# A change to a kernel

A Trainium2 kernel in Tile. Each change is traced through the code before it is run; then its result is given, and at the end why.

## The inputs

From the reference program:

~~~python
D_MODEL = 1024
BATCH = 1
SEQ = 1024
DEPTH = 1
N_META = 16
CONF_DIM = D_MODEL
CONF_KERNEL = 31
SSM_EXPAND = 2
D_INNER = SSM_EXPAND * D_MODEL
SSM_HEADDIM = 64
SSM_HEADS = D_INNER // SSM_HEADDIM
SSM_GROUPS = 4
HEADS_PER_GROUP = SSM_HEADS // SSM_GROUPS
D_STATE = 128
SSM_CONV = 7
CHUNK = 128
META_PAD = CHUNK - N_META
XBC_DIM = D_INNER + 2 * SSM_GROUPS * D_STATE
D_FF = -(-8 * D_MODEL // (3 * 256)) * 256
IN_SPLITS = (CONF_DIM, CONF_DIM, D_INNER, D_INNER, SSM_GROUPS * D_STATE, SSM_GROUPS * D_STATE,
             SSM_HEADS, SSM_HEADS, D_MODEL, D_MODEL)
IN_DIM = sum(IN_SPLITS)
EPS = 1e-6
kernel_name = "gated_conformer_bissd_hybrid_block"
_first_inputs = setup_inputs
_narrow_inputs = setup_inputs
~~~

The reference program's inputs, by name, type and shape:

~~~text
x: float32 [1, 1024, 1024]
meta_tokens: float32 [16, 1024]
norm_mix: float32 [1, 1024]
w_in: float32 [1, 1024, 9280]
conv_dw_w: float32 [1, 31, 1024]
conv_dw_b: float32 [1, 1024]
conv_ln_g: float32 [1, 1024]
conv_ln_b: float32 [1, 1024]
conv_out_w: float32 [1, 1024, 1024]
ssm_conv_w: float32 [1, 7, 3072]
ssm_conv_b: float32 [1, 3072]
dt_bias_f: float32 [1, 32]
dt_bias_b: float32 [1, 32]
a_log_f: float32 [1, 32]
a_log_b: float32 [1, 32]
ssm_d: float32 [1, 32]
ssm_norm_w: float32 [1, 2048]
ssm_out_w: float32 [1, 2048, 1024]
w_o: float32 [1, 1024, 1024]
norm_ffn: float32 [1, 1024]
w_gate: float32 [1, 1024, 2816]
w_up: float32 [1, 1024, 2816]
w_down: float32 [1, 2816, 1024]
norm_final: float32 [1024]
~~~

## The kernel

This version passes the check below.

~~~python
from contextlib import ExitStack
from itertools import cycle
import concourse.bass as bass
import concourse.tile as tile
from concourse import mybir
from concourse._compat import with_exitstack
F32 = mybir.dt.float32
F32R = mybir.dt.float32r
AF = mybir.ActivationFunctionType
ALU = mybir.AluOpType
PSUM = bass.MemoryType.PSUM
DRAM = bass.MemoryType.DRAM
P = 128
D = 1024
KC = D // P
T = 1024
NM = 16
TT = T + NM
NTT = T // P
NCH = NTT + 1
DI = 2048
G = 4
HG = 8
HD = 64
CG = HG * HD
NH = G * HG
FF = 2816
NFF = FF // P
KCONF = 31
KSSM = 7
NPC = 6
HDN = 0
DCN = 3
PARTS = (2, 5)
SEQ = "LsDbS0NO5t3e4Pb7eT1VCeM62b"
BGW = (0.15, 0.46, 0.29, 0.58, 1.05, 0.14, 0.62, 0.01)
BG0, BGI = 1.1, 4
ENG = dict(xw="g", xd="v", yy="g", ysz="v", sd="g")
BUFS = dict(xw=4, cc=3, vt=2, s_bl=2, gg=4, e=2, xt=2, btf=5)
LOA, LOB, LOC, LOD = "gg", "vv", "gv", "gv"
EPS = 1e-6
O_VAL, O_GATE, O_Z, O_XS, O_B, O_C, O_DT, O_GC, O_GS = 0, 1024, 2048, 4096, 6144, 6656, 7168, 7232, 8256
CH3 = ((0, 352), (352, 352), (704, 336))
HALF = ((0, 512), (512, 512))
def chunk_span(c):
    return (0, NM) if c == 0 else (NM + (c - 1) * P, P)
@with_exitstack
def tile_hybrid_block(
    ctx: ExitStack,
    tc: tile.TileContext,
    x, meta_tokens, norm_mix, w_in, conv_dw_w, conv_dw_b, conv_ln_g, conv_ln_b, conv_out_w,
    ssm_conv_w, ssm_conv_b, dt_bias_f, dt_bias_b, a_log_f, a_log_b, ssm_d, ssm_norm_w, ssm_out_w,
    w_o, norm_ffn, w_gate, w_up, w_down, norm_final, out,
):
    nc = tc.nc
    strict = [False]
    def follow(ins, last):
        if strict[0] and last[0] is not None:
            tc.add_manual_dep(ins.ins, last[0].ins.name,
                              mybir.DependencyInfo(mybir.DependencyClass.NoSync, mybir.DependencyReason.DATA),
                              reason="order")
        last[0] = ins
        return ins
    class InOrder:
        def __init__(self, eng):
            self.eng, self.last = eng, [None]
        def __getattr__(self, name):
            op = getattr(self.eng, name)
            return lambda *a, **k: follow(op(*a, **k), self.last)
    V, S, GP, PE, SP = nc.vector, InOrder(nc.scalar), nc.gpsimd, nc.tensor, nc.sync
    x = x[0]
    out = out[0]
    dram = ctx.enter_context(tc.tile_pool(name="dram", bufs=1, space=DRAM))
    const = ctx.enter_context(tc.tile_pool(name="const", bufs=1))
    wts = ctx.enter_context(tc.tile_pool(name="wts", bufs=2))
    lead = ctx.enter_context(tc.tile_pool(name="lead", bufs=1, side="right"))
    lead.tile([P, 8], F32, name="lead")
    small = ctx.enter_context(tc.tile_pool(name="small", bufs=4))
    d_x = [dram.tile([P, 4, TT], F32, name=f"d_x{g}") for g in range(G)]
    d_b = [dram.tile([P, TT], F32, name=f"d_b{g}") for g in range(G)]
    d_c = [dram.tile([P, TT], F32, name=f"d_c{g}") for g in range(G)]
    d_xt = [dram.tile([NCH, P, CG], F32, name=f"d_xt{g}") for g in range(G)]
    d_bt = [dram.tile([NCH, P, P], F32, name=f"d_bt{g}") for g in range(G)]
    d_sb = [dram.tile([NCH, P, CG], F32, name=f"d_sb{g}") for g in range(G)]
    d_sz = [dram.tile([NTT, P, CG], F32, name=f"d_sz{g}") for g in range(G)]
    d_vn = [dram.tile([P, 4, T], F32, name=f"d_vn{g}") for g in range(G)]
    d_gc = dram.tile([KC, P, T], F32, name="d_gc")
    d_gs = dram.tile([KC, P, T], F32, name="d_gs")
    d_cs = dram.tile([P, T], F32, name="d_cs")
    d_p = dram.tile([KC, P, T], F32, name="d_p")
    d_a = dram.tile([KC, P, T], F32, name="d_a")
    ones = const.tile([P, P], F32, name="ones")
    GP.memset(ones, 1.0)
    nhalf = const.tile([P, 16], F32, name="nhalf")
    GP.memset(nhalf, -0.5)
    ident = const.tile([P, P], F32, name="ident")
    m_le = const.tile([P, P], F32R, name="m_le")
    m_ge = const.tile([P, P], F32R, name="m_ge")
    ones_r = const.tile([P, P], F32R, name="ones_r")
    GP.memset(ones_r.bitcast(F32), 1.0)
    u_gt = const.tile([P, P], F32R, name="u_gt")
    u_lt = const.tile([P, P], F32R, name="u_lt")
    def mask(dst, src, mult, step, op):
        GP.affine_select(out=dst, in_=src, pattern=[[step, P]], compare_op=op, fill=0.0, base=0,
                         channel_multiplier=mult)
    mask(ident, ones, 1, -1, ALU.is_equal)
    mask(m_le, ones, -1, 1, ALU.is_ge)
    mask(m_ge, ones, 1, -1, ALU.is_ge)
    mask(u_gt, ones, 1, -1, ALU.is_gt)
    mask(u_lt, ones, -1, 1, ALU.is_gt)
    def rstd_of(dst, ss, n, scale):
        GP.tensor_scalar(out=dst, in0=ss, scalar1=scale, scalar2=EPS, op0=ALU.mult, op1=ALU.add)
        GP.tensor_tensor(out=dst, in0=dst, in1=nhalf[:n, : dst.shape[-1]], op=ALU.pow)
    plan = []
    ready = []
    unsplit = []
    def load_w(view, lo):
        a, b = view.shape[1], view.shape[2]
        wh = wts.tile([P, 2048], F32R, name="wh", tag="wh")
        wl = wts.tile([P, 2048], F32R, name="wl", tag="wl")
        h3 = wh[:, : a * b].rearrange("p (a b) -> p a b", b=b)
        l3 = wl[:, : a * b].rearrange("p (a b) -> p a b", b=b)
        st = a // 2
        for i in range(2):
            raw = wts.tile([P, 1024], F32, name="wraw", tag="wraw", bufs=2)
            r3 = raw[:, : st * b].rearrange("p (a b) -> p a b", b=b)
            SP.dma_start(out=r3, in_=view[:, i * st:(i + 1) * st, :])
            def split_w(r3=r3, sl=slice(i * st, (i + 1) * st), eng=V if lo[i] == "v" else GP):
                S.copy(out=h3[:, sl], in_=r3)
                eng.tensor_tensor(out=l3[:, sl], in0=r3, in1=h3[:, sl].bitcast(F32), op=ALU.subtract)
            if strict[0]:
                unsplit.append([3 + 2 * i, split_w])
            else:
                split_w()
        return h3, l3
    def split_due(n):
        for e_ in unsplit:
            e_[0] -= n
        while unsplit and unsplit[0][0] <= 0:
            unsplit.pop(0)[1]()
    def next_w(key):
        split_due(1000)
        while plan and len(ready) < 2:
            k, view, lo = plan.pop(0)
            ready.append((k, load_w(view, lo)))
        k, w = ready.pop(0)
        assert k == key, (k, key)
        return w
    def wview(w, c0, n):
        return w[:, c0:c0 + n].rearrange("(k p) n -> p k n", p=P)
    w_in0 = w_in[0]
    def add_plan(key, w, c0, lo, n=256):
        plan.append((key, wview(w, c0, n), lo))
    add_plan("dt", w_in0, O_DT, "gg", P)
    add_plan("z0", w_in0, O_Z, "gg")
    add_plan("z1", w_in0, O_Z + 256, "gg")
    AP = [(k.rstrip("0123456789"), int(k[-1])) for k in
          "g0 v0 z2 g1 x0 v1 z3 g2 bc0 v2 z4 g3 x1 v3 z5 bc1 x2 z6 x3 x4 bc2 x5 bc3 x6 x7 z7".split()]
    for k, i in AP:
        add_plan(f"{k}{i}", w_in0, {"g": O_GATE, "v": O_VAL, "bc": (O_B, O_C)[i % 2], "x": O_XS, "z": O_Z}[k]
                 + 256 * (i // 2 if k == "bc" else i), LOA)
    BGP = [(k, i) for i in range(4) for k in ("gc", "gs")]
    for k, i in BGP:
        add_plan(f"{k}{i}", w_in0, {"z": O_Z, "gc": O_GC, "gs": O_GS}[k] + 256 * i, LOB)
    for nm, w in (("s0", ssm_out_w[0][0:1024]), ("s1", ssm_out_w[0][1024:2048]), ("c", conv_out_w[0]), ("o", w_o[0])):
        for i in range(4):
            add_plan(f"{nm}{i}", w, 256 * i, LOB if nm == "s0" else LOC)
    def plan_down(i):
        plan.append((f"wd{i}", w_down[0][256 * i:256 * i + 256, :].rearrange("(k p) n -> p k n", p=P), LOD))
    for i in range(NFF // 2):
        add_plan(f"wg{i}", w_gate[0], 256 * i, LOD)
        add_plan(f"wu{i}", w_up[0], 256 * i, LOD)
        if i:
            plan_down(i - 1)
    plan_down(NFF // 2 - 1)
    last_mm = [None]
    def matmul(out_, **kw):
        follow(PE.matmul(out_, **kw), last_mm)
    def transpose(out_, in_, ident_):
        follow(PE.transpose(out_, in_, ident_), last_mm)
    def mm3_parts(ps, wh, wl, oph, opl, parts):
        K = len(wh)
        for k in range(K):
            for i, (a, b) in enumerate(((wh[k], oph[k]), (wh[k], opl[k]), (wl[k], oph[k]))):
                matmul(ps, lhsT=a, rhs=b, start=(k == 0 and i == 0), stop=(k == K - 1 and i == 2))
            if k + 1 in parts:
                yield
    def mm3(*args):
        for _ in mm3_parts(*args, ()):
            pass
    NPR = 80
    pr = const.tile([P, NPR + 248 + 168], F32, name="pr")
    R_NM, R_NF, R_CB, R_LG, R_LB, R_SB, R_SN = 0, 8, 16, 24, 32, 40, 64
    R_CW, R_SW = NPR, NPR + 248
    dch = const.tile([P, 16], F32, name="dch")
    dtb = const.tile([2 * NH, 16], F32, name="dtb")[:, 0:1]
    psA_ctx = ExitStack()
    psA = psA_ctx.enter_context(tc.tile_pool(name="psA", bufs=1, space=PSUM))
    ps_now = [psA, dict(mm=6, tp=2)]
    def ps_mm():
        return ps_now[0].tile([P, 512], F32, name="mm", tag="mm", bufs=ps_now[1]["mm"])
    def ps_tp():
        return ps_now[0].tile([P, 512], F32, name="tp", tag="tp", bufs=ps_now[1]["tp"])
    def prm(r, i):
        return pr[:, r + i:r + i + 1]
    sc_ctx = ExitStack()
    sc = sc_ctx.enter_context(tc.tile_pool(name="ssd_const", bufs=1))
    hn_ctx = ExitStack()
    hnp = hn_ctx.enter_context(tc.tile_pool(name="hn", bufs=1, side="right"))
    hnh = [hnp.tile([P, TT], F32R, name=f"hnh{k}") for k in range(KC)]
    hnl = [hnp.tile([P, TT], F32R, name=f"hnl{k}") for k in range(KC)]
    def rms_stat(junk, src, n):
        ss = small.tile([P, 1], F32, name="ss")
        rs = small.tile([P, 1], F32, name="rs")
        S.activation(out=junk[:n], in_=src[:n], func=AF.Square, accum_out=ss[:n])
        rstd_of(rs[:n], ss[:n], n, 1.0 / D)
        return rs
    def rms_rows(dst, src, n):
        rs = rms_stat(dst, src, n)
        V.tensor_scalar(out=dst[:n], in0=src[:n], scalar1=rs[:n], scalar2=None, op0=ALU.mult)
    def proj(wh, wl, j, spans, ps_of=None):
        for t0, n in spans:
            ps = (ps_of or ps_mm)()
            yield from mm3_parts(ps[:, :n], [wh[:, k, j * P:(j + 1) * P] for k in range(KC)],
                                 [wl[:, k, j * P:(j + 1) * P] for k in range(KC)],
                                 [h[:, t0:t0 + n] for h in hnh], [h[:, t0:t0 + n] for h in hnl],
                                 PARTS if ps_of else ())
            yield t0, n, ps
    def z_block(b, pool, ps_of, pool_w=2):
        wh, wl = next_w(f"z{b}")
        for i in range(NTT):
            ps = ps_of()
            sl = slice(NM + i * P, NM + (i + 1) * P)
            for k in range(KC):
                for q_, (a, bb) in enumerate(((hnh[k], wh), (hnh[k], wl), (hnl[k], wh))):
                    PE.matmul(ps[:, :256], lhsT=a[:, sl], rhs=bb[:, k, :], start=(k == 0 and q_ == 0),
                              stop=(k == KC - 1 and q_ == 2))
            zt = pool.tile([P, 512], F32, name="w512", tag="w512", bufs=pool_w)[:, :256]
            S.activation(out=zt, in_=ps[:, :256], func=AF.Silu)
            S.dma_start(out=d_sz[b // 2][i, :, (b % 2) * 256:(b % 2 + 1) * 256], in_=zt)
            yield
    run = lambda gen: [None for _ in gen]
    dt = sc.tile([P, NCH, 2 * NH], F32, name="dt")
    adh = sc.tile([P, NCH, 2 * NH], F32R, name="adh")
    adl = sc.tile([P, NCH, 2 * NH], F32R, name="adl")
    ea = sc.tile([P, NCH, 2 * NH], F32, name="ea")
    wd = sc.tile([P, NCH, 2 * NH], F32, name="wd")
    dec = sc.tile([P, NCH, 2 * NH], F32, name="dec")
    F_, B_ = slice(0, NH), slice(NH, 2 * NH)
    dp_ctx = ExitStack()
    dp = dp_ctx.enter_context(tc.tile_pool(name="dtp", bufs=1))
    u = dp.tile([2 * NH, TT], F32, name="u")
    def dt_chain():
        adt = dp.tile([P, NCH, 2 * NH], F32, name="adt")
        al = dp.tile([P, 2 * NH], F32, name="al")
        SP.dma_start(out=al[:, F_], in_=a_log_f[0:1, :].broadcast_to([P, NH]))
        SP.dma_start(out=al[:, B_], in_=a_log_b[0:1, :].broadcast_to([P, NH]))
        S.activation(out=al, in_=al, func=AF.Exp)
        raw = dp.tile([P, NCH, 2 * NH], F32, name="raw")
        GP.memset(raw, 0.0)
        GP.memset(adt, 0.0)
        for grp in ((0,), tuple(range(1, 9))):
            ps = ps_tp()
            for i, c in enumerate(grp):
                t0, n = chunk_span(c)
                PE.transpose(ps[:n, i * 64:(i + 1) * 64], u[:, t0:t0 + n], ident[:64, :64])
            n = chunk_span(grp[0])[1]
            V.tensor_copy(out=raw[:n, grp[0]:grp[-1] + 1].rearrange("p c h -> p (c h)"), in_=ps[:n, :64 * len(grp)])
        q = dp.tile([P, NCH, 2 * NH], F32, name="q")
        z = dp.tile([P, NCH, 2 * NH], F32, name="zz")
        z2 = dp.tile([P, NCH, 2 * NH], F32, name="z2")
        V.scalar_tensor_tensor(out=q, in0=raw, scalar=-1.0, in1=raw, op0=ALU.mult, op1=ALU.max)
        S.activation(out=q, in_=q, func=AF.Exp, scale=-1.0)
        V.tensor_scalar(out=z, in0=q, scalar1=2.0, scalar2=None, op0=ALU.add)
        V.reciprocal(out=z, in_=z)
        V.tensor_tensor(out=z, in0=z, in1=q, op=ALU.mult)
        V.tensor_tensor(out=z2, in0=z, in1=z, op=ALU.mult)
        V.tensor_scalar(out=q, in0=z2, scalar1=1.0 / 17, scalar2=None, op0=ALU.mult)
        for c in (15, 13, 11, 9, 7, 5, 3):
            V.scalar_tensor_tensor(out=q, in0=q, scalar=1.0 / c, in1=z2, op0=ALU.add, op1=ALU.mult)
        V.scalar_tensor_tensor(out=q, in0=q, scalar=1.0, in1=z, op0=ALU.add, op1=ALU.mult)
        V.tensor_scalar(out=raw, in0=raw, scalar1=0.0, scalar2=None, op0=ALU.max)
        V.scalar_tensor_tensor(out=dt, in0=q, scalar=2.0, in1=raw, op0=ALU.mult, op1=ALU.add)
        for n, c0, c1 in ((NM, 0, 1), (P, 1, NCH)):
            V.scalar_tensor_tensor(out=adt[:n, c0:c1], in0=dt[:n, c0:c1], scalar=-1.0,
                                   in1=al[:n].unsqueeze(1).broadcast_to([n, c1 - c0, 2 * NH]),
                                   op0=ALU.mult, op1=ALU.mult)
        S.copy(out=adh, in_=adt)
        V.tensor_tensor(out=adl, in0=adt, in1=adh.bitcast(F32), op=ALU.subtract)
    with tc.tile_pool(name="xload", bufs=2) as xl:
        xr = [xl.tile([P, D], F32, name=f"xr{c}", bufs=1) for c in range(NCH)]
        prow = xl
        def put_rows(name, n, parts, dst):
            t = prow.tile([P, P], F32, name=name, bufs=1)
            r = 0
            for ap in parts:
                SP.dma_start(out=t[r:r + ap.shape[0]], in_=ap)
                r += ap.shape[0]
            ps = ps_tp()
            PE.transpose(ps[:, :n], t[:n], ident[:n, :n])
            V.tensor_copy(out=pr[:, dst:dst + n], in_=ps[:, :n])
        def load_x(c):
            n = chunk_span(c)[1]
            SP.dma_start(out=xr[c][:n], in_=meta_tokens if c == 0 else x[(c - 1) * P:c * P])
        rows = lambda v: v.rearrange("(c p) -> c p", p=P)
        groups = ((0, 1, 2), (3, 4), (5, 6), (7, 8))
        for c in groups[0]:
            load_x(c)
        put_rows("pr0", 8, [rows(norm_mix[0])], R_NM)
        SP.dma_start(out=dtb[0:NH], in_=dt_bias_f[0].unsqueeze(1))
        SP.dma_start(out=dtb[NH:2 * NH], in_=dt_bias_b[0].unsqueeze(1))
        wdt = next_w("dt")
        for grp in groups[1:]:
            for c in grp:
                load_x(c)
        def norm_cols(grp):
            xn = []
            for c in grp:
                n = chunk_span(c)[1]
                t = xl.tile([P, D], F32, name="xn", bufs=5)
                rms_rows(t, xr[c], n)
                xn.append(t)
            g0 = chunk_span(grp[0])[0]
            w = sum(chunk_span(c)[1] for c in grp)
            for k in range(KC):
                ps = ps_tp()
                for i, c in enumerate(grp):
                    t0, n = chunk_span(c)
                    PE.transpose(ps[:, t0 - g0:t0 - g0 + n], xn[i][:n, k * P:(k + 1) * P], ident[:n, :n])
                S.activation(out=hnh[k][:, g0:g0 + w], in_=ps[:, :w], func=AF.Copy, scale=prm(R_NM, k))
                V.scalar_tensor_tensor(out=hnl[k][:, g0:g0 + w], in0=ps[:, :w], scalar=prm(R_NM, k),
                                       in1=hnh[k][:, g0:g0 + w].bitcast(F32), op0=ALU.mult, op1=ALU.subtract)
                yield
        def dt_proj(grp):
            g0 = chunk_span(grp[0])[0]
            w = sum(chunk_span(c)[1] for c in grp)
            for t0, n, ps in proj(*wdt, 0, ((g0, w),)):
                V.tensor_scalar(out=u[:, t0:t0 + n], in0=ps[:2 * NH, :n], scalar1=dtb, scalar2=None, op0=ALU.add)
        zg = z_block(0, xl, ps_mm, 4)
        run(norm_cols(groups[0]))
        for g, grp in enumerate(groups):
            dt_proj(grp)
            nc_ = norm_cols(groups[g + 1]) if g + 1 < len(groups) else iter(())
            for n_ in range(2):
                if n_ == HDN:
                    next(nc_, None)
                    next(nc_, None)
                next(zg)
            run(nc_)
        run(zg)
        put_rows("pr1", 72, [rows(norm_ffn[0]), rows(conv_dw_b[0]), rows(conv_ln_g[0]),
                             rows(conv_ln_b[0]), rows(ssm_conv_b[0]), rows(ssm_norm_w[0])], R_NF)
        cw = conv_dw_w[0].rearrange("k (c p) -> (k c) p", p=P)
        sw = ssm_conv_w[0].rearrange("k (c p) -> (k c) p", p=P)
        for i in range(2):
            put_rows(f"pr{2 + i}", 124, [cw[124 * i:124 * i + 124]], R_CW + 124 * i)
        for i in range(2):
            put_rows(f"pr{4 + i}", 84, [sw[84 * i:84 * i + 84]], R_SW + 84 * i)
        zg = z_block(1, xl, ps_mm, 4)
        for _ in range(3):
            next(zg)
        dt_chain()
        run(zg)
        sd2 = ssm_d[0].rearrange("(t j) -> j t", j=2)
        for j in range(2):
            SP.dma_start(out=dch[j * HD:(j + 1) * HD], in_=sd2[j:j + 1, :].broadcast_to([HD, 16]))
    dp_ctx.close()
    def decays():
        def sums(dst, dsl, m):
            ps = ps_tp()
            for i, a_ in enumerate((adh, adl)):
                PE.matmul(ps[:, :NCH * NH], lhsT=m, rhs=a_[:, :, dsl], start=(i == 0), stop=(i == 1))
            S.activation(out=dst[:, :, dsl], in_=ps[:, :NCH * NH].rearrange("p (c h) -> p c h", h=NH), func=AF.Exp)
        for dst, dsl, m in ((ea, F_, m_le), (ea, B_, m_ge), (wd, F_, u_gt), (wd, B_, u_lt), (dec, F_, ones_r)):
            sums(dst, dsl, m)
            yield
        sums(dec, B_, ones_r)
        V.tensor_tensor(out=wd, in0=wd, in1=dt, op=ALU.mult)
        yield
    SPAN_R = ((NM, 512), (NM + 512, 512))
    psA_ctx.close()
    psB_ctx = ExitStack()
    psB = psB_ctx.enter_context(tc.tile_pool(name="psB", bufs=1, space=PSUM))
    ps_now[:] = [psB, dict(mm=4, tp=1)]
    cv_ctx = ExitStack()
    cv = cv_ctx.enter_context(tc.tile_pool(name="cv", bufs=2))
    csum = cv.tile([P, T], F32, name="csum", bufs=1)
    xps = [cv.tile([P, TT + 6], F32, name=f"xp{i}", bufs=1) for i in range(4)]
    aps = [cv.tile([P, TT + 15], F32, name=f"ap{i}", bufs=1) for i in range(2)]
    for t in xps:
        GP.memset(t[:, :3], 0.0)
        GP.memset(t[:, TT + 3:], 0.0)
    for t in aps:
        GP.memset(t[:, TT:], 0.0)
    rings = {"xp": cycle(xps), "ap": cycle(aps)}
    later = []
    def after(n, fn):
        later.append([n, fn])
    def tick():
        for e_ in later:
            e_[0] -= 1
        while later and later[0][0] <= 0:
            later.pop(0)[1]()
    def conv(out_, src, w, taps, n, bias, add=None):
        acc = psB.tile([P, 1536], F32, name="acc", tag="acc", bufs=1)[:, :n]
        sl = lambda k: src[:, taps[k]:taps[k] + n]
        if bias is None:
            V.tensor_scalar(out=acc, in0=sl(0), scalar1=w(0), scalar2=None, op0=ALU.mult)
        else:
            V.tensor_scalar(out=acc, in0=sl(0), scalar1=w(0), scalar2=bias, op0=ALU.mult, op1=ALU.add)
        for k in range(1, len(taps)):
            last = k == len(taps) - 1 and add is None
            V.scalar_tensor_tensor(out=out_ if last else acc, in0=sl(k), scalar=w(k), in1=acc,
                                   op0=ALU.mult, op1=ALU.add)
        if add is not None:
            V.tensor_tensor(out=out_, in0=acc, in1=add, op=ALU.add)
    sgs = []
    def conf_gate(b):
        w = next_w(f"g{b}")
        for j in range(2):
            sg = cv.tile([P, TT], F32, name="sg", bufs=2)
            for t0, n, ps in proj(*w, j, CH3):
                S.activation(out=sg[:, t0:t0 + n], in_=ps[:, :n], func=AF.Sigmoid)
            sgs.append(sg)
            tick()
    def conf_val(b):
        w = next_w(f"v{b}")
        for j in range(2):
            sg = sgs.pop(0)
            ap = next(rings["ap"])
            for t0, n, ps in proj(*w, j, CH3):
                with tc.high_priority():
                    V.tensor_tensor(out=ap[:, t0:t0 + n], in0=ps[:, :n], in1=sg[:, t0:t0 + n], op=ALU.mult)
            conformer(2 * b + j, ap)
            tick()
    def conformer(i, ap):
        w = lambda k: pr[:, R_CW + k * 8 + i:R_CW + k * 8 + i + 1]
        part = None
        for k in range(KCONF - NPC, KCONF):
            src = ap[:, 1 + k:1 + k + T]
            t = cv.tile([P, T], F32, name="tap", bufs=5)
            if k < KCONF - 2:
                S.activation(out=t, in_=src, func=AF.Copy, scale=w(k))
            else:
                GP.tensor_scalar(out=t, in0=src, scalar1=w(k), scalar2=None, op0=ALU.mult)
            if part is not None:
                GP.tensor_tensor(out=t, in0=t, in1=part, op=ALU.add)
            part = t
        acc = cv.tile([P, T], F32, name="cacc", bufs=2)
        conv(acc, ap, w, list(range(1, 1 + KCONF - NPC)), T, prm(R_CB, i), add=part)
        def done():
            SP.dma_start(out=d_a[i], in_=acc)
            if i == 0:
                GP.tensor_copy(out=csum, in_=acc)
            else:
                GP.tensor_tensor(out=csum, in0=csum, in1=acc, op=ALU.add)
            if i == KC - 1:
                SP.dma_start(out=d_cs, in_=csum)
        after(6, done)
    def ssm_tile(t, w, j, dst):
        xp = next(rings["xp"])
        for t0, n, ps in proj(*w, j, CH3):
            S.copy(out=xp[:, 3 + t0:3 + t0 + n], in_=ps[:, :n])
        xa = cv.tile([P, TT], F32, name="xa", bufs=3)
        wk = lambda k: pr[:, R_SW + k * 24 + t:R_SW + k * 24 + t + 1]
        conv(xa, xp, wk, list(range(KSSM)), TT, None)
        def done():
            S.activation(out=xa, in_=xa, func=AF.Silu, bias=prm(R_SB, t))
            S.dma_start(out=dst, in_=xa)
        after(2, done)
        tick()
    def gate_block(key, b, dst, pool, ps_of, pool_w=2):
        w = next_w(f"{key}{b}")
        for j in range(2):
            for done in proj(*w, j, SPAN_R, ps_of):
                if done is None:
                    yield
                    continue
                t0, n, ps = done
                gt = pool.tile([P, 512], F32, name="w512", tag="w512", bufs=pool_w)
                S.copy(out=gt, in_=ps)
                SP.dma_start(out=dst[2 * b + j, :, t0 - NM:t0 - NM + n], in_=gt)
                yield
    def bc_block(b):
        w = next_w(f"bc{b}")
        for j in range(2):
            g = 2 * (b // 2) + j
            ssm_tile(16 + 4 * (b % 2) + g, w, j, (d_b, d_c)[b % 2][g])
    def xs_block(b):
        w = next_w(f"x{b}")
        for j in range(2):
            t = 2 * b + j
            ssm_tile(t, w, j, d_x[t // 4][:, t % 4, :])
    def z_in_turn(i):
        for n_, _ in enumerate(z_block(i, cv, ps_mm, 3)):
            if n_ % 4 == 3:
                tick()
    steps = {"g": conf_gate, "v": conf_val, "bc": bc_block, "x": xs_block, "z": z_in_turn}
    dc = decays()
    for n_, (k, i) in enumerate(AP):
        steps[k](i)
        if n_ > DCN:
            next(dc, None)
    while later:
        tick()
    cv_ctx.close()
    psB_ctx.close()
    psp = ctx.enter_context(tc.tile_pool(name="psp", bufs=1, space=PSUM))
    PSB = dict(mm=1, tp=2, yo=2, ss=1, yd=1, cb=1)
    ps_ring = cycle(("mm", "yo", "ss", "cb", "yo", "yd"))
    bg_ring = [cycle(("mm", "ss", "yd"))]
    def pb(tag):
        return psp.tile([P, 512], F32, name=tag, tag=tag, bufs=PSB[tag])
    def pc():
        return pb(next(ps_ring))
    sd_ctx = ExitStack()
    sd = sd_ctx.enter_context(tc.tile_pool(name="sd", bufs=2))
    opp_box = []
    def op_tile():
        h = opp_box[0].tile([P, 512], F32R, name="oph", tag="oph")
        l = opp_box[0].tile([P, 512], F32R, name="opl", tag="opl")
        return h, l
    def split(dst, src, lo_eng):
        S.copy(out=dst[0], in_=src)
        lo_eng.tensor_tensor(out=dst[1], in0=src, in1=dst[0].bitcast(F32), op=ALU.subtract)
    def load_vn(kh):
        op = []
        for hh in range(2):
            for k in range(KC):
                raw = wts.tile([P, 1024], F32, name="wraw", tag="wraw", bufs=2)[:, :512]
                SP.dma_start(out=raw, in_=d_vn[2 * kh + k // 4][:, k % 4, hh * 512:(hh + 1) * 512])
                h, l = op_tile()
                w = prm(R_SN, KC * kh + k)
                S.activation(out=h, in_=raw, func=AF.Copy, scale=w)
                V.scalar_tensor_tensor(out=l, in0=raw, scalar=w, in1=h.bitcast(F32), op0=ALU.mult, op1=ALU.subtract)
                op.append((h, l))
        return op
    def gemm(op, key, ps_of, parts=()):
        for b in range(4):
            wh, wl = next_w(f"{key}{b}")
            for hh in range(2):
                for j in range(2):
                    js = slice(j * P, (j + 1) * P)
                    ps = ps_of()
                    yield from mm3_parts(ps, [wh[:, k, js] for k in range(KC)], [wl[:, k, js] for k in range(KC)],
                                         [t[0] for t in op[hh * KC:(hh + 1) * KC]],
                                         [t[1] for t in op[hh * KC:(hh + 1) * KC]], parts)
                    yield 2 * b + j, hh, ps
    def background():
        for k, i in BGP:
            if k == "z":
                yield from z_block(i, sd, ps_bg, 2)
            else:
                yield from gate_block(k, i, d_gc if k == "gc" else d_gs, sd, ps_bg)
        hn_ctx.close()
        opp_box.append(ctx.enter_context(tc.tile_pool(name="ops", bufs=16, side="right")))
        op = load_vn(0)
        yield
        for done in gemm(op, "s0", ps_bg, PARTS):
            if done is None:
                yield
                continue
            i, hh, ps = done
            pt = sd.tile([P, 512], F32, name="w512", tag="w512", bufs=2)
            S.copy(out=pt, in_=ps)
            SP.dma_start(out=d_p[i, :, hh * 512:(hh + 1) * 512], in_=pt)
            yield
    ps_bg = lambda: pb(next(bg_ring[0]))
    bg = background()
    bg_acc = [0.0]
    strict[0] = True
    def step_bg(n):
        bg_acc[0] += n
        while bg_acc[0] >= 1:
            bg_acc[0] -= 1
            next(bg, None)
            split_due(1)
    def hbc(t, c, h0, nh, n, w):
        return t[:n, c, h0:h0 + nh].unsqueeze(2).broadcast_to([n, nh, w])
    v3 = lambda t, w=HD: t.rearrange("p (h w) -> p h w", w=w)
    def scaled_x(xt, c, h0, n):
        xw = sd.tile([P, CG], F32, name="xw", bufs=BUFS["xw"])
        (GP if ENG["xw"] == "g" else V).tensor_tensor(out=v3(xw[:n]), in0=v3(xt[:n]), in1=hbc(wd, c, h0, HG, n, HD), op=ALU.mult)
        return xw
    def split_over(t):
        h, l = sd.tile([P, CG], F32R, name="sbh", bufs=1), t.bitcast(F32R)
        S.copy(out=h, in_=t)
        V.tensor_tensor(out=l, in0=t, in1=h.bitcast(F32), op=ALU.subtract)
        return h, l
    def split_small(t):
        h, l = (sd.tile([P, P], F32R, name=n_, bufs=BUFS["cc"]) for n_ in ("cch", "ccl"))
        S.copy(out=h, in_=t)
        V.tensor_tensor(out=l, in0=t, in1=h.bitcast(F32), op=ALU.subtract)
        return h, l
    def state_step(s_old, bt, xw, c, h0, n, name):
        st = pb("yo")
        matmul(st, lhsT=bt[:n], rhs=xw[:n], start=True, stop=True)
        s_new = sd.tile([P, CG], F32, name=name)
        if s_old is None:
            V.tensor_copy(out=s_new, in_=st)
        else:
            (GP if ENG["sd"] == "g" else V).tensor_tensor(out=v3(s_new), in0=v3(s_old), in1=hbc(dec, c, h0, HG, P, HD), op=ALU.mult)
            V.tensor_tensor(out=s_new, in0=s_new, in1=st, op=ALU.add)
        return s_new
    def backward(g):
        hb = NH + g * HG
        s_b = None
        for c in range(NCH - 1, -1, -1):
            t0, n = chunk_span(c)
            xc = sd.tile([P, 4, P], F32, name="xc", bufs=3)
            SP.dma_start(out=xc[:, :, :n], in_=d_x[g][:, :, t0:t0 + n])
            bc = sd.tile([P, P], F32, name="bc")
            SP.dma_start(out=bc[:, :n], in_=d_b[g][:, t0:t0 + n])
            ps = pb("tp")
            for j in range(4):
                transpose(ps[:n, j * P:(j + 1) * P], xc[:, j, :n], ident)
            xt = sd.tile([P, CG], F32, name="xt", bufs=BUFS["xt"])
            S.copy(out=xt[:n], in_=ps[:n])
            SP.dma_start(out=d_xt[g][c, :n], in_=xt[:n])
            yield
            ps = pb("tp")
            transpose(ps[:n, :P], bc[:, :n], ident)
            bt = sd.tile([P, P], F32, name="bt", bufs=BUFS["btf"])
            S.copy(out=bt[:n], in_=ps[:n, :P])
            SP.dma_start(out=d_bt[g][c, :n], in_=bt[:n])
            if c >= 2:
                xw = scaled_x(xt, c, hb, n)
            yield
            if c >= 2:
                s_b = state_step(s_b, bt, xw, c, hb, n, "s_b")
                SP.dma_start(out=d_sb[g][c - 1], in_=s_b)
            yield
    state = {}
    def first_state(g):
        xt = sd.tile([P, CG], F32, name="xt", bufs=BUFS["xt"])
        SP.dma_start(out=xt[:NM], in_=d_xt[g][0, :NM])
        bt = sd.tile([P, P], F32, name="bt", bufs=BUFS["btf"])
        SP.dma_start(out=bt[:NM], in_=d_bt[g][0, :NM])
        xw = scaled_x(xt, 0, g * HG, NM)
        def go():
            state[g] = state_step(None, bt, xw, 0, g * HG, NM, "s_f")
        return go
    class Chunk:
        def __init__(self, g, c):
            self.g, self.c = g, c
            self.hf, self.hb = g * HG, NH + g * HG
        def sel(self, dst, src, h0, back):
            GP.affine_select(out=dst, in_=hbc(src, self.c, h0, 4, P, P), pattern=[[0, 4], [-1 if back else 1, P]],
                             compare_op=ALU.is_ge, fill=0.0, base=0, channel_multiplier=1 if back else -1)
        def load(self):
            g, c = self.g, self.c
            self.first = first_state(g) if c == 1 else None
            t0 = chunk_span(c)[0]
            self.xt = sd.tile([P, CG], F32, name="xt", bufs=BUFS["xt"])
            SP.dma_start(out=self.xt, in_=d_xt[g][c])
            self.bt = sd.tile([P, P], F32, name="bt", bufs=BUFS["btf"])
            SP.dma_start(out=self.bt, in_=d_bt[g][c])
            bc = sd.tile([P, P], F32, name="bc")
            SP.dma_start(out=bc, in_=d_b[g][:, t0:t0 + P])
            self.cc = sd.tile([P, P], F32, name="cc", bufs=3)
            SP.dma_start(out=self.cc, in_=d_c[g][:, t0:t0 + P])
            ps = pb("cb")
            matmul(ps[:, :P], lhsT=bc, rhs=self.cc, start=True, stop=True)
            self.cbf, self.cbb = ps[:, P:2 * P], ps[:, 2 * P:3 * P]
            V.tensor_tensor(out=self.cbf, in0=ps[:, :P], in1=m_le.bitcast(F32), op=ALU.mult)
            V.tensor_tensor(out=self.cbb, in0=ps[:, :P], in1=m_ge.bitcast(F32), op=ALU.mult)
            self.e, self.gg = [], []
            self.weigh(0)
            self.ccs = split_small(self.cc)
        def weigh(self, h4):
            gg = sd.tile([P, 4, P], F32, name="gg", bufs=BUFS["gg"])
            hs_ = lambda h0, h: dt[:, self.c, h0 + h4 + h:h0 + h4 + h + 1]
            for h in range(4):
                S.activation(out=gg[:, h], in_=self.cbf, func=AF.Copy, scale=hs_(self.hf, h))
            for h in range(4):
                V.scalar_tensor_tensor(out=gg[:, h], in0=self.cbb, scalar=hs_(self.hb, h), in1=gg[:, h],
                                       op0=ALU.mult, op1=ALU.add)
            self.gg.append(gg)
        def select(self, h4):
            self.sels = []
            if h4:
                self.weigh(h4)
            for src in (adh, adl):
                for back in (0, 1):
                    s_ = sd.tile([P, 4, P], F32R, name="sel", bufs=4)
                    self.sel(s_, src.bitcast(F32), (self.hb if back else self.hf) + h4, back)
                    self.sels.append(s_)
        def scores(self, h4):
            ss = pb("ss")
            for q_, s_ in enumerate(self.sels):
                matmul(ss, lhsT=(u_gt, u_lt)[q_ % 2], rhs=s_.rearrange("p h l -> p (h l)"),
                          start=(q_ == 0), stop=(q_ == 3))
            e = sd.tile([P, 4, P], F32, name="e", bufs=BUFS["e"])
            S.activation(out=e.rearrange("p h l -> p (h l)"), in_=ss, func=AF.Exp)
            V.tensor_tensor(out=e, in0=e, in1=self.gg[h4 // 4], op=ALU.mult)
            self.e.append(e)
        def outputs(self):
            g, c = self.g, self.c
            if self.first:
                self.first()
            t0 = chunk_span(c)[0]
            xc = sd.tile([P, 4, P], F32, name="xc", bufs=3)
            SP.dma_start(out=xc, in_=d_x[g][:, :, t0:t0 + P])
            self.sz = sd.tile([P, CG], F32, name="sz", bufs=3)
            SP.dma_start(out=self.sz, in_=d_sz[g][c - 1])
            if c < NCH - 1:
                s_bl = sd.tile([P, CG], F32, name="s_bl", bufs=BUFS["s_bl"])
                SP.dma_start(out=s_bl, in_=d_sb[g][c])
            if c < NCH - 1:
                self.xw = scaled_x(self.xt, c, self.hf, P)
                s_bl = split_over(s_bl)
            yd = pb("yd")
            for h in range(HG):
                matmul(yd[(h % 2) * HD:(h % 2 + 1) * HD, (h // 2) * P:(h // 2 + 1) * P],
                          lhsT=self.xt[:, h * HD:(h + 1) * HD], rhs=self.e[h // 4][:, h % 4, :], start=True, stop=True)
            self.ydt = xc
            (GP if ENG["xd"] == "g" else V).tensor_tensor(out=xc, in0=xc, in1=dch[:, 4 * g:4 * g + 4].unsqueeze(2).broadcast_to([P, 4, P]), op=ALU.mult)
            V.tensor_tensor(out=self.ydt, in0=yd.rearrange("p (a l) -> p a l", l=P), in1=xc, op=ALU.add)
            self.s_bl = s_bl if c < NCH - 1 else None
        def off_diag(self):
            g, c, s_bl = self.g, self.c, self.s_bl
            self.y = sd.tile([P, CG], F32, name="y", bufs=3)
            yo = pb("yo")
            matmul(yo, lhsT=self.cc, rhs=state[g], start=True, stop=True)
            V.tensor_tensor(out=v3(self.y), in0=v3(yo), in1=hbc(ea, c, self.hf, HG, P, HD), op=ALU.mult)
            if c < NCH - 1:
                yo = pb("yo")
                for q_, (i, j) in enumerate(((0, 0), (0, 1), (1, 0))):
                    matmul(yo, lhsT=self.ccs[i], rhs=s_bl[j], start=(q_ == 0), stop=(q_ == 2))
                y2 = sd.tile([P, CG], F32, name="y2", tag="vt", bufs=BUFS["vt"])
                V.tensor_tensor(out=v3(y2), in0=v3(yo), in1=hbc(ea, c, self.hb, HG, P, HD), op=ALU.mult)
                (GP if ENG["yy"] == "g" else V).tensor_tensor(out=self.y, in0=self.y, in1=y2, op=ALU.add)
        def carry(self):
            if self.c < NCH - 1:
                state[self.g] = state_step(state[self.g], self.bt, self.xw, self.c, self.hf, P, "s_f")
        def gated(self):
            ydk = pb("tp")
            for j in range(4):
                transpose(ydk[:, j * P:(j + 1) * P], self.ydt[:, j], ident)
            V.tensor_tensor(out=self.y, in0=ydk, in1=self.y, op=ALU.add)
            (GP if ENG["ysz"] == "g" else V).tensor_tensor(out=self.y, in0=self.y, in1=self.sz, op=ALU.mult)
        def squares(self):
            s1 = small.tile([P, 1], F32, name="ss")
            self.rs = small.tile([P, 1], F32, name="rs")
            S.activation(out=self.sz, in_=self.y, func=AF.Square, accum_out=s1)
            rstd_of(self.rs, s1, P, 1.0 / CG)
        def scale(self):
            S.activation(out=self.y, in_=self.y, func=AF.Copy, scale=self.rs)
        def store(self):
            g, i = self.g, self.c - 1
            vps = pb("tp")
            for j in range(4):
                transpose(vps[:, j * P:(j + 1) * P], self.y[:, j * P:(j + 1) * P], ident)
            vt = sd.tile([P, 4, P], F32, name="vt", tag="vt", bufs=BUFS["vt"])
            S.copy(out=vt, in_=vps.rearrange("p (a l) -> p a l", l=P))
            SP.dma_start(out=d_vn[g][:, :, i * P:(i + 1) * P], in_=vt)
    step_bg(BGI)
    for n_, _ in enumerate(backward(0)):
        if n_ == 3 * NCH - 9:
            bg_ring[0] = cycle(("mm",))
        step_bg(BG0)
    chunks = [Chunk(g, c) for g in range(G) for c in range(1, NCH)]
    NCK = len(chunks)
    chunks[0].load()
    step_bg(1)
    for h4 in (0, 4):
        chunks[0].select(h4)
        chunks[0].scores(h4)
        step_bg(1)
    nb = iter(())
    for f in range(NCK + 1):
        cur = chunks[f] if f < NCK else None
        nxt = chunks[f + 1] if f + 1 < NCK else None
        old = chunks[f - 1] if f else None
        if f % NTT == 0:
            nb = backward(f // NTT + 1) if f // NTT + 1 < G else iter(())
        ahead = lambda: next(nb, None)
        extra = ahead if f % NTT < 2 else (lambda: None)
        work = dict(
            L=lambda: nxt and nxt.load(), s=lambda: nxt and nxt.select(0), S=lambda: nxt and nxt.scores(0),
            t=lambda: nxt and nxt.select(4), T=lambda: nxt and nxt.scores(4),
            D=lambda: cur and cur.outputs(), O=lambda: cur and cur.off_diag(), C=lambda: cur and cur.carry(),
            M=lambda: cur and cur.gated(), N=lambda: old and old.squares(), P=lambda: old and old.scale(),
            V=lambda: old and old.store(), b=ahead, e=extra)
        for k in SEQ:
            if k in work:
                work[k]()
            else:
                step_bg(BGW[int(k)])
    bg_ring[0] = cycle(("mm", "ss", "yd", "cb"))
    step_bg(1000)
    strict[0] = False
    sd_ctx.close()
    sc_ctx.close()
    mg_ctx = ExitStack()
    mg = mg_ctx.enter_context(tc.tile_pool(name="mg", bufs=2))
    part = [mg.tile([P, T], F32, name=f"part{i}", bufs=1) for i in range(KC)]
    def gate(src, i, ts):
        gt = mg.tile([P, 512], F32, name="mgt", bufs=3)
        SP.dma_start(out=gt, in_=src[i, :, ts])
        S.activation(out=gt, in_=gt, func=AF.Sigmoid)
        return gt
    def halves(hh):
        return slice(hh * 512, hh * 512 + 512)
    ln = {}
    def ln_load(hh):
        cs = mg.tile([P, 512], F32, name="lcs", bufs=2)
        SP.dma_start(out=cs, in_=d_cs[:, halves(hh)])
        ln[hh] = (cs,)
    def ln_center(hh):
        ts = halves(hh)
        cs, = ln[hh]
        ps = pb("tp")
        with tc.issue_after(last_mm[0].ins):
            PE.matmul(ps, lhsT=ones, rhs=cs, start=True, stop=True)
        mean = mg.tile([P, 512], F32, name="mean", bufs=1)
        S.activation(out=mean, in_=ps, func=AF.Copy, scale=1.0 / D)
        ca = []
        for i in range(KC):
            t = mg.tile([P, 512], F32, name="lnt", bufs=16)
            SP.dma_start(out=t, in_=d_a[i, :, ts])
            V.tensor_tensor(out=t, in0=t, in1=mean, op=ALU.subtract)
            sq = mg.tile([P, 512], F32, name="sq", bufs=2)
            S.activation(out=sq, in_=t, func=AF.Square)
            if i == 0:
                GP.tensor_copy(out=cs, in_=sq)
            else:
                GP.tensor_tensor(out=cs, in0=cs, in1=sq, op=ALU.add)
            ca.append(t)
        ln[hh] = cs, ca
    def ln_stats(hh):
        cs = ln[hh][0]
        ps2 = pb("tp")
        for m in range(4):
            PE.matmul(ps2[:, m:m + 1], lhsT=cs[:, m * P:(m + 1) * P], rhs=ones[:, 0:1], start=True, stop=True)
        ss = small.tile([P, 4], F32, name="lnss")
        V.tensor_copy(out=ss, in_=ps2[:, :4])
        rs = small.tile([P, 4], F32, name="lnrs")
        rstd_of(rs, ss, P, 1.0 / D)
        ln[hh] += (rs,)
    def ln_apply(hh):
        _, ca, rs = ln[hh]
        ps3 = pb("tp")
        for m in range(4):
            PE.matmul(ps3[:, m * P:(m + 1) * P], lhsT=rs[:, m:m + 1].broadcast_to([P, P]), rhs=ident,
                      start=True, stop=True)
        for i in range(KC):
            V.tensor_tensor(out=ca[i], in0=ca[i], in1=ps3, op=ALU.mult)
            S.activation(out=ca[i], in_=ca[i], func=AF.Silu, scale=prm(R_LG, i), bias=prm(R_LB, i))
    def ln_split(hh):
        res = []
        for t in ln[hh][1]:
            o = op_tile()
            split(o, t, V)
            res.append(o)
        return res
    LN_STEPS = {1: (ln_load, 0), 2: (ln_center, 0), 3: (ln_load, 1), 4: (ln_center, 1), 5: (ln_stats, 0), 7: (ln_apply, 0), 9: (ln_stats, 1), 15: (ln_apply, 1)}
    op = load_vn(1)
    for n_, (i, hh, ps) in enumerate(gemm(op, "s1", pc)):
        ts = halves(hh)
        gt = gate(d_gs, i, ts)
        p0 = mg.tile([P, 512], F32, name="p0", bufs=2)
        SP.dma_start(out=p0, in_=d_p[i, :, ts])
        V.tensor_tensor(out=p0, in0=ps, in1=p0, op=ALU.add)
        V.tensor_tensor(out=part[i][:, ts], in0=p0, in1=gt, op=ALU.mult)
        if n_ in LN_STEPS:
            LN_STEPS[n_][0](LN_STEPS[n_][1])
    op = ln_split(0) + ln_split(1)
    for i, hh, ps in gemm(op, "c", pc):
        ts = halves(hh)
        gt = gate(d_gc, i, ts)
        V.tensor_tensor(out=gt, in0=ps, in1=gt, op=ALU.mult)
        V.tensor_tensor(out=part[i][:, ts], in0=part[i][:, ts], in1=gt, op=ALU.add)
    mop = []
    for hh in range(2):
        for i in range(KC):
            t = op_tile()
            split(t, part[i][:, halves(hh)], V)
            mop.append(t)
    mg_ctx.close()
    hsp = ctx.enter_context(tc.tile_pool(name="hs", bufs=1))
    hs = [hsp.tile([P, D], F32, name=f"hs{i}") for i in range(NTT)]
    for i in range(NTT):
        SP.dma_start(out=hs[i], in_=x[i * P:(i + 1) * P])
    h2 = [None] * (2 * KC)
    xn = [None] * NTT
    ffp = ctx.enter_context(tc.tile_pool(name="ffp", bufs=2))
    def row_tile():
        return ffp.tile([P, D], F32, name="act", tag="act", bufs=8)
    todo = []
    def norm2_rows(i, added):
        if i:
            with tc.issue_after(added.ins):
                V.tensor_scalar(out=xn[i - 1][0], in0=hs[i - 1], scalar1=xn[i - 1][1], scalar2=None, op0=ALU.mult)
        if i < NTT:
            t = row_tile()
            xn[i] = t, rms_stat(t, hs[i], P)
    def norm2_cols(half, k):
        ps = pb("tp")
        for i in range(4):
            PE.transpose(ps[:, i * P:(i + 1) * P], xn[4 * half + i][0][:, k * P:(k + 1) * P], ident)
        hi, lo = h2[half * KC + k] = op_tile()
        S.activation(out=hi, in_=ps, func=AF.Copy, scale=prm(R_NF, k))
        V.scalar_tensor_tensor(out=lo, in0=ps, scalar=prm(R_NF, k), in1=hi.bitcast(F32),
                               op0=ALU.mult, op1=ALU.subtract)
    for b in range(4):
        wh, wl = next_w(f"o{b}")
        for i in range(NTT):
            ps = pc()
            sl = slice(i % 4 * P, (i % 4 + 1) * P)
            if b == 3 and i == 6:
                todo = list(range(KC))
            for k in range(KC):
                mh, ml = mop[i // 4 * KC + k]
                for q_, (a, bb) in enumerate(((mh, wh), (mh, wl), (ml, wh))):
                    PE.matmul(ps[:, :256], lhsT=a[:, sl], rhs=bb[:, k, :], start=(k == 0 and q_ == 0),
                              stop=(k == KC - 1 and q_ == 2))
                if todo and k % 2:
                    norm2_cols(0, todo.pop(0))
            o = hs[i][:, 256 * b:256 * b + 256]
            added = V.tensor_tensor(out=o, in0=o, in1=ps[:, :256], op=ALU.add)
            if b == 3:
                norm2_rows(i, added)
    norm2_rows(NTT, added)
    todo = list(range(KC))
    def gate_up(s):
        res = [[row_tile().bitcast(F32R) for _ in range(2)] for _ in range(2)]
        sgs = []
        for key in ("wg", "wu"):
            wh, wl = next_w(f"{key}{s}")
            for hh in range(2):
                ts = halves(hh)
                for j in range(2):
                    js = slice(j * P, (j + 1) * P)
                    ps = pc()
                    o = h2[hh * KC:(hh + 1) * KC]
                    mm3(ps, [wh[:, k, js] for k in range(KC)], [wl[:, k, js] for k in range(KC)],
                        [t[0] for t in o], [t[1] for t in o])
                    if todo:
                        with tc.issue_after(last_mm[0].ins):
                            while todo:
                                norm2_cols(1, todo.pop(0))
                    if key == "wg":
                        sg = ffp.tile([P, 512], F32, name="fsg", bufs=6)
                        S.activation(out=sg, in_=ps, func=AF.Silu)
                        sgs.append(sg)
                        continue
                    sg = sgs.pop(0)
                    ah, al_ = res[j]
                    V.tensor_tensor(out=sg, in0=ps, in1=sg, op=ALU.mult)
                    S.copy(out=ah[:, ts], in_=sg)
                    V.tensor_tensor(out=al_[:, ts], in0=sg, in1=ah[:, ts].bitcast(F32), op=ALU.subtract)
        return res
    def down(s, res, after=None):
        wh, wl = next_w(f"wd{s}")
        for i in range(NTT):
            sl = slice(i * P, (i + 1) * P)
            for t0, n in HALF:
                ps = pc()
                for k in range(2):
                    for q_, (a, bb) in enumerate(((res[k][0], wh), (res[k][0], wl), (res[k][1], wh))):
                        PE.matmul(ps, lhsT=a[:, sl], rhs=bb[:, k, t0:t0 + n], start=(k == 0 and q_ == 0),
                                  stop=(k == 1 and q_ == 2))
                added = V.tensor_tensor(out=hs[i][:, t0:t0 + n], in0=hs[i][:, t0:t0 + n], in1=ps, op=ALU.add)
                if after:
                    after(i, slice(t0, t0 + n), added)
    nf = ffp.tile([P, D], F32, name="nf", bufs=1)
    SP.dma_start(out=nf, in_=norm_final.unsqueeze(0).broadcast_to([P, D]))
    sums, late = {}, []
    def final_norm(i, ts, added):
        ss = sums[i, ts.start] = small.tile([P, 1], F32, name="ss")
        o = ffp.tile([P, 512], F32, name="fsg", bufs=6)
        S.activation(out=o, in_=hs[i][:, ts], func=AF.Square, accum_out=ss)
        last = i == NTT - 1
        if last:
            if ts.start == 0:
                sums[i] = wts.tile([P, D], F32, name="wraw", tag="wraw", bufs=2)
            added = V.tensor_tensor(out=sums[i][:, ts], in0=hs[i][:, ts], in1=nf[:, ts], op=ALU.mult)
        if ts.start == 0:
            return
        rs = small.tile([P, 1], F32, name="rs")
        GP.tensor_tensor(out=rs, in0=sums[i, 0], in1=ss, op=ALU.add)
        rstd_of(rs, rs, P, 1.0 / D)
        if late:
            j, r_ = late.pop()
            with tc.issue_after(added.ins):
                V.scalar_tensor_tensor(out=hs[j], in0=hs[j], scalar=r_, in1=nf, op0=ALU.mult, op1=ALU.mult)
            SP.dma_start(out=out[j * P:(j + 1) * P], in_=hs[j])
        late.append((i, rs))
        if last:
            for (t0, n), q in zip(HALF, (SP, S)):
                h_ = sums[i][:, t0:t0 + n]
                if t0 == 0:
                    V.tensor_scalar(out=h_, in0=h_, scalar1=rs, scalar2=None, op0=ALU.mult)
                else:
                    S.activation(out=h_, in_=h_, func=AF.Copy, scale=rs)
                q.dma_start(out=out[i * P:(i + 1) * P, t0:t0 + n], in_=h_)
    prev = None
    for s in range(NFF // 2):
        res = gate_up(s)
        if prev is not None:
            down(s - 1, prev)
        prev = res
    down(NFF // 2 - 1, prev, final_norm)
_INS = ['x', 'meta_tokens', 'norm_mix', 'w_in', 'conv_dw_w', 'conv_dw_b', 'conv_ln_g', 'conv_ln_b', 'conv_out_w',
        'ssm_conv_w', 'ssm_conv_b', 'dt_bias_f', 'dt_bias_b', 'a_log_f', 'a_log_b', 'ssm_d', 'ssm_norm_w', 'ssm_out_w',
        'w_o', 'norm_ffn', 'w_gate', 'w_up', 'w_down', 'norm_final']
_OUTS = [((1, 1024, 1024), 'float32')]
def kernel(**inputs):
    import numpy as _np
    import concourse.bacc as _bacc
    import concourse.tile as _tile
    from concourse import mybir as _mybir
    from concourse.bass_utils import run_bass_kernel_spmd as _run
    nc = _bacc.Bacc("TRN2", target_bir_lowering=False, num_devices=1)
    arrays, args = {}, []
    for name in _INS:
        a = _np.ascontiguousarray(inputs[name])
        arrays[f"in_{name}_dram"] = a
        args.append(nc.dram_tensor(f"in_{name}_dram", a.shape, _mybir.dt.from_np(a.dtype), kind="ExternalInput").ap())
    for i, (shape, dtype) in enumerate(_OUTS):
        dt = _mybir.dt.from_np(_np.dtype(dtype))
        args.append(nc.dram_tensor(f"out_{i}_dram", shape, dt, kind="ExternalOutput").ap())
    with _tile.TileContext(nc) as tc:
        tile_hybrid_block(tc, *args)
    r = _run(nc, [arrays], core_ids=[0])
    got = tuple(r.results[0][f"out_{i}_dram"] for i in range(len(_OUTS)))
    return got[0]
~~~

## The check

Each version is built for the chip and then run in the instruction-level simulator with its race detector on. The run must end, and the outputs must be finite and agree with the reference within bounds. A version can fail by a data race, a semaphore race, a deadlock, NaN or inf, wrong values, a read of memory that it has not written, or a refusal by the build. The simulator fills memory that was never written with NaN and refuses most reads of bytes that still belong to an earlier tile. Tile gives a tile its slot at its first write; tiles of one tag take their slots in the order in which the code first writes them, while other ready work may be reordered; a deadlock over slots is found when the kernel is built.

## Change 1, to the kernel above

~~~diff
--- before.py
+++ after.py
@@ -524,17 +524,20 @@
         S.copy(out=dst[0], in_=src)
         lo_eng.tensor_tensor(out=dst[1], in0=src, in1=dst[0].bitcast(F32), op=ALU.subtract)
     def load_vn(kh):
-        op = []
+        op, fills = [], []
         for hh in range(2):
             for k in range(KC):
-                raw = wts.tile([P, 1024], F32, name="wraw", tag="wraw", bufs=2)[:, :512]
-                SP.dma_start(out=raw, in_=d_vn[2 * kh + k // 4][:, k % 4, hh * 512:(hh + 1) * 512])
-                h, l = op_tile()
-                w = prm(R_SN, KC * kh + k)
-                S.activation(out=h, in_=raw, func=AF.Copy, scale=w)
-                V.scalar_tensor_tensor(out=l, in0=raw, scalar=w, in1=h.bitcast(F32), op0=ALU.mult, op1=ALU.subtract)
-                op.append((h, l))
-        return op
+                def fill(hh=hh, k=k, i=len(op)):
+                    raw = wts.tile([P, 1024], F32, name="wraw", tag="wraw", bufs=2)[:, :512]
+                    SP.dma_start(out=raw, in_=d_vn[2 * kh + k // 4][:, k % 4, hh * 512:(hh + 1) * 512])
+                    h, l = op[i]
+                    w = prm(R_SN, KC * kh + k)
+                    S.activation(out=h, in_=raw, func=AF.Copy, scale=w)
+                    V.scalar_tensor_tensor(out=l, in0=raw, scalar=w, in1=h.bitcast(F32), op0=ALU.mult,
+                                           op1=ALU.subtract)
+                op.append(op_tile())
+                fills.append(fill)
+        return op, fills
     def gemm(op, key, ps_of, parts=()):
         for b in range(4):
             wh, wl = next_w(f"{key}{b}")
@@ -554,9 +557,15 @@
                 yield from gate_block(k, i, d_gc if k == "gc" else d_gs, sd, ps_bg)
         hn_ctx.close()
         opp_box.append(ctx.enter_context(tc.tile_pool(name="ops", bufs=16, side="right")))
-        op = load_vn(0)
+        op, fills = load_vn(0)
         yield
+        def fill3():
+            for _ in range(3):
+                if fills:
+                    fills.pop(0)()
+        fill3()
         for done in gemm(op, "s0", ps_bg, PARTS):
+            fill3()
             if done is None:
                 yield
                 continue
@@ -855,7 +864,9 @@
             res.append(o)
         return res
     LN_STEPS = {1: (ln_load, 0), 2: (ln_center, 0), 3: (ln_load, 1), 4: (ln_center, 1), 5: (ln_stats, 0), 7: (ln_apply, 0), 9: (ln_stats, 1), 15: (ln_apply, 1)}
-    op = load_vn(1)
+    op, fills = load_vn(1)
+    for fill in fills:
+        fill()
     for n_, (i, hh, ps) in enumerate(gemm(op, "s1", pc)):
         ts = halves(hh)
         gt = gate(d_gs, i, ts)
~~~

### Trace

1. The diff, hunk by hunk.
 - `load_vn`: the 16 loads become closures `fill`. `op_tile()` is still called 16 times (tags `oph`, `opl`, 16 slots each). The tag `wraw` (2 slots) is now requested inside each `fill`.
 - `background`: `fill3()` runs up to three closures, once before `gemm(op, "s0", ps_bg, PARTS)` and again on each item that generator yields.
 - Tail: `load_vn(1)` returns the closures and all are run at once.
 No PSUM tag, shape or DRAM index changes.

2. Closure binding. `def fill(hh=hh, k=k, i=len(op)):` evaluates `len(op)` before `op.append(op_tile())`, so i runs 0..15 and equals 8*hh+k. `kh` is fixed per call. `h, l = op[i]` is therefore the pair that the earlier code made for the same hh and k. This closes.

3. Does a matmul read an operand before its fill is written in the code? PARTS is (2, 5), so `mm3_parts` yields after k=1 and k=4, and `gemm` yields again at the end.
 - Before gemm: fills 0, 1, 2. The first trip reads op[0], op[1].
 - First yield: fills 3, 4, 5. Next matmuls read op[2..4].
 - Second yield: fills 6, 7, 8. Next read op[5..7].
 - Third yield (a result): fills 9, 10, 11. The tile j=1, hh=0 reads op[0..7] again.
 - Its first two yields: fills 12, 13, 14, then 15.
 - hh=1 begins with all 16 filled.
 Every read follows its write. The `oph`/`opl` tiles are first written in order 0..15, with 16 slots each. This closes at `fill3()` standing first in the loop body.

4. DRAM source. The fills read `d_vn[2 * kh + k // 4]`, groups 0 and 1 for kh=0. They are emitted no earlier than the old loads, so any `store` that preceded the old reads also precedes these. This closes.

5. The tag `wraw`: who else writes it while the fills are spread out? `load_w` takes two `wraw` tiles, with `SP.dma_start(out=r3, in_=view[:, i * st:(i + 1) * st, :])`. When `strict[0]` holds it does not read them at once: `unsplit.append([3 + 2 * i, split_w])`. The readers are emitted after 3 and 5 calls of `split_due(1)`. `strict[0] = True` is set before the first `step_bg`, and `strict[0] = False` comes only after `step_bg(1000)`. The whole background therefore runs with deferred splits.
 In the code before the change, `load_vn(0)` ran in one piece between `gate_block("gs", 3)` and the first `next_w("s00")`. The load of s00 was issued inside `next_w("gs3")`. That block yields 2*2*3 = 12 times, so its splits at ticks 3 and 5 had been emitted and `unsplit` was empty.

6. The first trips of the new loop by hand, as writes of `wraw`:
 - The step after the bare `yield`: `fill3()` issues f0, f1, f2. Each is read right away by `S.activation` and `V.scalar_tensor_tensor`.
 - `gemm` starts: `next_w("s00")` calls `split_due(1000)` on an empty list. `ready` holds one entry, so it loads s01: tiles A and B, two DMAs. `unsplit` is [3, split A], [5, split B]. Two slots, both held once f1 and f2 are released.
 - Matmuls k=0, 1, then the first yield. The loop body runs `fill3()` before `if done is None: yield`, so no `split_due(1)` has run. f3 asks for a third `wraw` tile.
 The order of first writes is f0, f1, f2, A, B, f3, f4, f5. f3 can be written only when A or B gives up its slot.

7. Can A or B be released before f3 is written? A's readers are `S.copy(out=h3[:, sl], in_=r3)` and the subtract on `eng`, both in `split_w`. B's are the same. After f3..f5 are emitted, control returns to `step_bg`, where `split_due(1)` brings the counts to 2 and 4. Two more trips pass, with fills 6..8 and 9..11, before the first count reaches 0. So split A is emitted after the activations of f3..f11, and split B later still.

8. Could the scheduler move split A ahead, since it depends on nothing in the fills? `S` is `InOrder(nc.scalar)`, and `follow` with `strict[0]` adds `tc.add_manual_dep` from each scalar instruction to the previous one. The copies of A and B thus depend, through that chain, on `S.activation(out=h, in_=raw, func=AF.Copy, scale=w)` of f3. The cycle:
 - the f3 activation needs the f3 DMA;
 - the f3 DMA needs the slot of A or B;
 - that slot needs `S.copy` of A or B;
 - that `S.copy` must come after the f3 activation.
 Neither slot breaks the cycle, since both copies lie later in the chain. The Trainium skill also calls ScalarE's queue strict FIFO, so no reordering on the chip would rescue such an order.

9. Does any flush come sooner? `next_w` with its `split_due(1000)` is next called for b=1, after four output tiles, which is 12 yields. By then all the fills have been emitted. Nothing intervenes before f3.

10. The tail hunk. `load_vn(1)` runs with `strict[0] = False`, where `load_w` splits at once. Each fill reads its `raw` right after writing it. The 16 new `oph`/`opl` tiles wait for readers of the s0 operands, which were all emitted earlier. This closes.

11. Weighing. Bindings, operand order, the DRAM source and the tail hold. The `wraw` ring does not: f3 stands between the DMAs of s01 and their deferred splits, and the ScalarE chain places those splits after f3's reader. The cycle rests on code order and explicit dependencies rather than timing, so it is certain on every schedule. The forecast is a slot deadlock found when the kernel is built.

Verdict before the run: it deadlocks (chance of passing: 3 in 100).

### Result

The version deadlocked.

~~~text
DeadlockException: Deadlock detected!
Tile xc_11001 (needed by I-11002, InstDMACopy from kernel.py::712) is waiting for a slot of tag 'xc' (without tag= or offset=, a tile's tag is its name) of pool 'sd' (bufs=3); all of that tag's slots are held by xc_10547, xc_10791, xc_10813.
Tile cc_11164 (needed by I-11165, InstDMACopy from kernel.py::670) is waiting for a slot of tag 'cc' (without tag= or offset=, a tile's tag is its name) of pool 'sd' (bufs=3); all of that tag's slots are held by cc_10520, cc_10764, cc_10974.
Tile sz_11193 (needed by I-11194, InstDMACopy from kernel.py::714) is waiting for a slot of tag 'sz' (without tag= or offset=, a tile's tag is its name) of pool 'sd' (bufs=3); all of that tag's slots are held by sz_10549, sz_10793, sz_11003.
Tile s_bl_11195 (needed by I-11196, InstDMACopy from kernel.py::717) is waiting for a slot of tag 's_bl' (without tag= or offset=, a tile's tag is its name) of pool 'sd' (bufs=2); all of that tag's slots are held by s_bl_10795, s_bl_11005.
Tile bc_10972 (needed by I-10973, InstDMACopy from kernel.py::668) is waiting for a slot of tag 'bc' (without tag= or offset=, a tile's tag is its name) of pool 'sd' (bufs=2); all of that tag's slots are held by bc_10762, bc_10815.
Tile sel_10858 (needed by I-10859, InstTensorScalarAffineSelect from kernel.py::657) is waiting for a slot of tag 'sel' (without tag= or offset=, a tile's tag is its name) of pool 'sd' (bufs=4); all of that tag's slots are held by sel_10783, sel_10785, sel_10787, sel_10789.
Tile wraw_10683 (needed by I-10684, InstDMACopy from kernel.py::532) is waiting for a slot of tag 'wraw' (without tag= or offset=, a tile's tag is its name) of pool 'wts' (bufs=2); all of that tag's slots are held by wraw_10672, wraw_10674.
If the tiles on a line above must be live at the same time, raise bufs= for their tag or give some of them another tag.
  line 1035, in kernel: with _tile.TileContext(nc) as tc:
~~~

## Trying a fix

Step 8 found this fault: wraw_10683 is f3's tile, and its holders wraw_10672 and wraw_10674 are the s01 pieces A and B. Their deferred splits must be emitted before f3. Flushing `unsplit` inside `fill` supplies that without a new tag or space; the other lines fit a stall behind it.

~~~diff
--- before.py
+++ after.py
@@ -529,4 +529,5 @@
             for k in range(KC):
                 def fill(hh=hh, k=k, i=len(op)):
+                    split_due(1000)
                     raw = wts.tile([P, 1024], F32, name="wraw", tag="wraw", bufs=2)[:, :512]
                     SP.dma_start(out=raw, in_=d_vn[2 * kh + k // 4][:, k % 4, hh * 512:(hh + 1) * 512])
~~~

With `split_due(1000)` first, both s01 copies precede f3's activation in the ScalarE chain, and every `wraw` slot has its readers emitted before its next write. The early splits write `wh` and `wl` slots whose gs3 matmuls are already emitted. No buffer is added and the arithmetic is unchanged. All fills finish before the next weight load. What remains is a second slot cycle that the first may hide; code order shows none. Chance of passing: 91 in 100.

The patched version passed the check.

The pass confirms that no slot cycle remains and the outputs agree; the patched version was not run on a chip. The patch cures the fault for the check and keeps the spread fills. It gives up the deferral of s01's splits. "Their deferred splits must be emitted before f3" is too strict: one of the two pieces must be split before f3. Its slot then serves f3 and, once f3's readers are done, the later fills in turn, even while the other piece is still held. The flush emits both. The tail's flushes find `unsplit` empty; no run tested that hunk alone.

## Why change 1 failed

The rule that decides is stated with the check: tiles of one tag are first written in the order in which the code writes them. When the next tile of a tag is due, at least one slot must therefore be able to come free without it. The build deadlocks when every slot is held by a tile with a reader that depends on that next tile, as A and B do on f3. The order of the ScalarE readers comes from `follow`, in the code. Before the change, `load_vn(0)` ran in one piece while `unsplit` was empty, so no deferred reader stood behind a fill.

On a chip. The build stops while the instructions are being ordered, so no program exists and nothing reaches a chip.

The trace in hindsight. Steps 6 to 8 decided it. Recounted: 12 yields in the last `gate_block`, counts 3 and 5, fills 3 to 11 ahead of the first split; all agree with the code. The patched version's pass supports steps 2, 3, 4 and 10, since bindings, operand order and DRAM source are unchanged there, and the tail gains only flushes of an empty list. The trace named no second fault, and the run showed none.

To carry over. When loads that share a tag are spread over a loop, list every other user of that tag whose readers are emitted later, and check whether such tiles can hold every slot of the tag while a dependency, such as an in-order chain, places a reader of each behind the new load's own reader.
